# A change to a kernel

A Trainium2 kernel in raw Bass. Each change is traced through the code before it is run; then its result is given, and at the end why.

## The inputs

From the reference program:

~~~python
D_MODEL = 1024
BATCH = 1
SEQ = 256
DEPTH = 1
RET_HEADS = 4
RET_DK = 64
RET_DV = 128
RET_CHUNK = 128
RET_THETA = 10000.0
MOBA_HEADS = 8
MOBA_DH = 64
MOBA_BLOCK = 256
MOBA_TOPK = 3
MOBA_Q_CHUNK = 16
ROPE_THETA = 500000.0
ROPE_DIM = MOBA_DH // 4
RET_QK_W = RET_HEADS * RET_DK
RET_V_W = RET_HEADS * RET_DV
MOBA_W = MOBA_HEADS * MOBA_DH
D_MIX = RET_V_W + MOBA_W
D_IN = 2 * RET_QK_W + 2 * RET_V_W + 3 * MOBA_W
SPLITS = [int(v) for v in np.cumsum([RET_QK_W, RET_QK_W, RET_V_W, RET_V_W, MOBA_W, MOBA_W])]
N_EXPERTS = 32
TOP_K = 4
D_EXPERT = D_MODEL
SWIGLU_LIMIT = 7.0
SWIGLU_ALPHA = 1.702
MOE_BLOCK = 256
RMS_EPS = 1e-5
GN_EPS = 1e-6
NEG_INF = -1e30
kernel_name = "hybrid_retention_moba_moe_layer"
_drawn_inputs = setup_inputs
def setup_inputs(seed: int = 0) -> dict:
    key = jax.random.key(seed)
    ks = jax.random.split(key, 13)
    f32 = jnp.float32
    nrm = lambda k, shape, scale: jax.random.normal(k, shape, f32) * scale
    return {
        "x": nrm(ks[0], (BATCH, SEQ, D_MODEL), 1.0),
        "norm1_w": 1.0 + nrm(ks[1], (DEPTH, D_MODEL), 0.02),
        "w_in": nrm(ks[2], (DEPTH, D_MODEL, D_IN), D_MODEL ** -0.5),
        "ret_norm_w": 1.0 + nrm(ks[3], (DEPTH, RET_V_W), 0.02),
        "w_out": nrm(ks[4], (DEPTH, D_MIX, D_MODEL), D_MIX ** -0.5),
        "norm2_w": 1.0 + nrm(ks[5], (DEPTH, D_MODEL), 0.02),
        "w_router": nrm(ks[6], (DEPTH, D_MODEL, N_EXPERTS), D_MODEL ** -0.5),
        "b_router": nrm(ks[7], (DEPTH, N_EXPERTS), 0.01),
        "w1": nrm(ks[8], (DEPTH, N_EXPERTS, D_MODEL, 2 * D_EXPERT), D_MODEL ** -0.5),
        "b1": nrm(ks[9], (DEPTH, N_EXPERTS, 2 * D_EXPERT), 0.01),
        "w2": nrm(ks[10], (DEPTH, N_EXPERTS, D_EXPERT, D_MODEL), D_EXPERT ** -0.5),
        "b2": nrm(ks[11], (DEPTH, N_EXPERTS, D_MODEL), 0.01),
        "final_norm_w": 1.0 + nrm(ks[12], (D_MODEL,), 0.02),
    }
def setup_inputs(seed=0):
    import zlib
    import numpy as np
    out = dict(_drawn_inputs(seed))
    spreads = {}
    factors = {'b1': 8.0, 'b2': 8.0, 'final_norm_w': 2.884}
    for name, (base, spread) in spreads.items():
        noise = np.random.default_rng([zlib.crc32(name.encode()), seed]).standard_normal(out[name].shape)
        drawn = base * np.exp(spread * noise) if base else spread * noise
        out[name] = jnp.asarray(drawn.astype(out[name].dtype))
    for name, factor in factors.items():
        out[name] = (out[name] * factor).astype(out[name].dtype)
    return out
~~~

## The kernel

This version passes the check below. Parts that the changes do not touch are left out, as marked.

~~~python
import concourse.bass as bass
from concourse import mybir
from contextlib import ExitStack
F32 = mybir.dt.float32
BF16 = mybir.dt.bfloat16
I32 = mybir.dt.int32
ALU = mybir.AluOpType
ACT = mybir.ActivationFunctionType
AX = mybir.AxisListType
P = 128
SEQ = 256
T = SEQ // P
D = 1024
C = D // P
RET_HEADS, RET_DK, RET_DV = 4, 64, 128
MOBA_HEADS, MOBA_DH, MOBA_ROPE = 8, 64, 16
D_IN = 3072
E = 32
TOPK = 4
F = 1024
SLOTS = 64
ROUNDS = SEQ // SLOTS
BANK = 512
LIMIT, ALPHA = 7.0, 1.702
RMS_EPS, GN_EPS = 1e-5, 1e-6
SLOTS_1M = 24
SLOT_COLS = 2048
PAIRS = SLOTS_1M // 2
WIN_COLS = SLOT_COLS // C
# ... lines 30 to 32 left out
W1_CHUNKS = C // 2
W2_CHUNKS = C // 4
STEP_CHUNKS = W1_CHUNKS + W2_CHUNKS
ROUND_CHUNKS = E * STEP_CHUNKS
PEEL = 7
UNROLL = 12
# ... lines 39 to 45 stand in the diff
WARM_TOPK, WARM_PLACE = 24, 16
WARM_X, WARM_WIN = 26, 12
DGE_SCRATCH = 1024
RQ, RK, RV, RG, MQ, MK, MV = 0, 256, 512, 1024, 1536, 2048, 2560
CHUNK_COL = [MQ, MK, MQ + 256, MK + 256, MV, MV + 256, RQ, RK, RV, RV + 256, RG, RG + 256]
FIRST_ORDER = [0, 1, 2, 3, 4, 5, 10, 11, 6, 8, 7, 9]
WOUT_ORDER = [2, 3, 0, 1]
KEPT_PARTS = [("ident", P), ("slot", 2 * SLOTS), ("row", E)]
HEAD_PARTS = [("before", P), ("causal", P), ("decay", RET_HEADS * SEQ), ("ret_cos", T * RET_DK), ("ret_sin", T * RET_DK),
# ... lines 55 to 58 left out
def col(e):
    return slice(e, e + 1) if isinstance(e, int) else bass.ds(e, 1)
def half_cols(half):
    return slice(half * BANK, (half + 1) * BANK)
def local_expert(i, j):
    return i * UNROLL + j
def step_chunks(j):
    return W1_CHUNKS if j == 0 else W2_CHUNKS if j == E else STEP_CHUNKS
def down_chunk(j, k):
    return k if j == E else k - W1_CHUNKS
def place_in_stream(j, k):
    return k if j == 0 else j * STEP_CHUNKS - W2_CHUNKS + k
def pair_of(j, k):
# ... lines 72 to 78 stand in the diff
    x_v = x.rearrange("b (t p) d -> p (b t) d", p=P)
    out_v = out.rearrange("b (t p) d -> p (b t) d", p=P)
    win_v = w_in.rearrange("l (c p) n -> p (l c) n", p=P)
    wout_v = w_out.rearrange("l (c p) n -> p (l c) n", p=P)
    w1_v = w1.rearrange("l e (q p s) n -> (l e) q p (s n)", p=P, s=2)
    w2_v = w2.rearrange("l e (q p s) n -> (l e) q p (s n)", p=P, s=4)
    ctx = ExitStack()
    with ctx:
        def sb(name, shape, dt=F32):
            return ctx.enter_context(nc.sbuf_tensor(name, shape, dt))
        def sem(name):
            return ctx.enter_context(nc.semaphore(name))
        ctx.enter_context(nc.allow_non_contiguous_dma(reason="norm weights, one element per partition and tile"))
        PS = ctx.enter_context(nc.psum_tensor("PS", [P, 8 * BANK], F32))
        def bank(b, n=1):
            return PS[:, b * BANK:(b + n) * BANK]
        ring = sb("ring", [P, SLOTS_1M, SLOT_COLS])
        cst = sb("cst", [P, KEPT_COLS])
        resid = sb("resid", [P, T, D])
        work = sb("work", [P, 12 * SEQ + 5 * SEQ])
# ... lines 99 to 106 left out
        stat = sb("stat", [P, 64])
# ... lines 108 to 128 left out
        ident, before, causal = (c_at[n] for n in ("ident", "before", "causal"))
# ... lines 130 to 146 left out
        qkT = work[:, 0:12 * SEQ].rearrange("p (i n) -> p i n", n=SEQ)
        prob = work[:, 3072:3840].rearrange("p (s n) -> p s n", s=2)
        n1_rows = work[0:C, 3072:3200]
        probT = ring[:, HEAD_CHUNKS + 6, 0:768].rearrange("p (s n) -> p s n", s=2)
        decayed = prob
        retw = ring[:, HEAD_CHUNKS + 6, 768:1280]
        ret = nat[:, :, RQ:RQ + 512]
        h2T = work[:, 0:2048].rearrange("p (t c n) -> p t c n", t=T, c=C)
        lT = work[:, 3072:3328].rearrange("p (t n) -> p t n", t=T)
        b1_sb = work[0:2 * E, 3328:4352]
        b2_sb = work[2 * E:3 * E, 3328:4352]
        dump = work[:, 2048:2048 + D]
        dump_end = work[:, 1280:1280 + D]
        fnw = ring[:, 2 * (ROUND_CHUNKS % PAIRS), 0:D]
        gh = work[:, 0:512].rearrange("p (c s) -> p c s", c=C)
        pick = work[:, 512:640].rearrange("p (t s) -> p t s", t=T)
        pickg = work[:, 640:896].rearrange("p (t s) -> p t s", t=T)
        putb = work[:, 896:1152]
        bsel = work[0:2 * E, 1152:1216]
        g_sb = work[:, 1280:1792]
# ... lines 167 to 178 stand in the diff
        cst_in = sem("cst_in")
        ident_in = sem("ident_in")
        n1w_in = sem("n1w_in")
        n1wT_done = sem("n1wT_done")
        win0_in = sem("win0_in")
        small_in = sem("small_in")
        fnw_in = sem("fnw_in")
# ... lines 186 to 191 left out
        sumsq_ready = sem("sumsq_ready")
        var_ready = sem("var_ready")
        std_ready = sem("std_ready")
        rstd_ready = sem("rstd_ready")
# ... lines 196 to 237 left out
        pick_ready = sem("pick_ready")
        pickg_ready = sem("pickg_ready")
        put_done = sem("put_done")
        put_ready = sem("put_ready")
# ... lines 242 to 248 left out
        gh_ready = sem("gh_ready")
        gate_ready = sem("gate_ready")
        lin_ready = sem("lin_ready")
        glin_ready = sem("glin_ready")
        sig_ready = sem("sig_ready")
        act_ready = sem("act_ready")
# ... lines 255 to 260 stand in the diff
        def run_experts(eng, step, r):
            for j in range(PEEL):
                step(r, 0, j)
            with eng.Fori(0, ITERS) as i:
                for j in range(PEEL, PEEL + UNROLL):
                    step(r, i, j)
            step(r, 0, LAST)
            step(r, 0, E)
        def up_done(j, n):
            return n * STEP_CHUNKS + (HEAD_CHUNKS + (W1_CHUNKS if j == 0 else W1_CHUNKS - W2_CHUNKS))
        def down_done(j, n):
            return n * STEP_CHUNKS + (HEAD_CHUNKS + (0 if j == E else W1_CHUNKS))
        block = ctx.enter_context(nc.Block())
        @block.sync
        def _(sp):
            def load_win(j, c0, c1, done):
                dst = ring[:, j, :].rearrange("p (c n) -> p c n", c=C)
                cols = slice(CHUNK_COL[j], CHUNK_COL[j] + WIN_COLS)
                sp.dma_start(dst[:, c0:c1, :], win_v[:, c0:c1, cols]).then_inc(done, 16)
            for half in range(2):
                sp.dma_start(resid[:, 0, half_cols(half)], x_v[:, 0, half_cols(half)]).then_inc(x_in[half], 16)
            load_win(0, 0, C // 2, win0_in)
            sp.dma_start(resid[:, 1, :], x_v[:, 1, :]).then_inc(x_in[2], 16)
            load_win(0, C // 2, C, head_full[0])
            load_win(1, 0, C, head_full[1])
            sp.dma_start(head_cst, consts[:, KEPT_COLS:]).then_inc(cst_in, 16)
            for j in range(2, WIN_CHUNKS):
                load_win(j, 0, C, head_full[j])
            for j, pair in enumerate(WOUT_ORDER):
                s = WIN_CHUNKS + j
                dst = ring[:, s, :].rearrange("p (c n) -> p c n", c=2)
                sp.dma_start(dst, wout_v[:, 2 * pair:2 * pair + 2, :]).then_inc(head_full[s], 16)
            sp.dma_start(cst[:, P:], consts[:, P:KEPT_COLS]).then_inc(small_in, 16)
            for q in range(C // 2):
                sp.dma_start(n2w[:, 2 * q:2 * q + 2], norm2_w[0, 2 * q * P:2 * (q + 1) * P]
                             .rearrange("(p s) -> p s", s=2)).then_inc(small_in, 16)
            sp.dma_start(retw, ret_norm_w.broadcast_to([P, 512])).then_inc(retw_in, 16)
            sp.dma_start(brb, b_router.broadcast_to([P, E])).then_inc(small_in, 16)
            sp.dma_start(wr.rearrange("p (q s) n -> p q (s n)", s=2),
                         w_router.rearrange("l (q p s) n -> p (l q) (s n)", p=P, s=2)).then_inc(small_in, 16)
# ... lines 301 to 307 stand in the diff
            for g in FIRST_ORDER:
                if g == 10:
                    sp.wait_ge(decayed_ready, RET_HEADS)
                    sp.wait_ge(chunk_used, WIN_CHUNKS)
                elif g == 11:
                    sp.wait_ge(probT_ready, MOBA_HEADS)
                    sp.wait_ge(pv_done, 4)
                    sp.wait_ge(ret_done, RET_HEADS)
                    for v in range(2):
                        sp.dma_start(b1_sb[v * E:(v + 1) * E, :], b1[0, :, v * F:(v + 1) * F]).then_inc(late_in, 16)
                    sp.dma_start(b2_sb, b2[0, :, :]).then_inc(late_in, 16)
                    sp.wait_ge(gated, T)
                elif g == 8:
                    sp.wait_ge(retT_done, 2)
                else:
                    sp.wait_ge(chunk_used, min(2 * g + 2, HEAD_CHUNKS))
# ... lines 324 to 327 left out
            def step_loads(r, i, j):
                for k in range(step_chunks(j)):
                    g = place_in_stream(j, k)
                    if g < PAIRS:
                        if isinstance(r, int):
                            continue
                        sp.wait_ge(chunk_used, r * ROUND_CHUNKS + HEAD_CHUNKS)
                    else:
                        sp.wait_ge(chunk_used, r * ROUND_CHUNKS + i * (UNROLL * STEP_CHUNKS)
                                   + (HEAD_CHUNKS + g - PAIRS + 1))
                    load(r, i, j, k)
            run_experts(sp, step_loads, 0)
            sp.wait_ge(most_ready, 1)
            most_v = sp.value_load(most_i[0:1, 0:1], min_val=0, max_val=SEQ)
            with sp.If(most_v > SLOTS):
                with sp.Fori(1, ROUNDS) as r:
                    run_experts(sp, step_loads, r)
                sp.wait_ge(chunk_used, ROUNDS * ROUND_CHUNKS + HEAD_CHUNKS)
# ... lines 346 to 353 stand in the diff
        def _(act):
            act.dma_start(ident, consts[:, 0:P]).then_inc(ident_in, 16)
            act.dma_start(n1_rows, norm1_w.rearrange("l (c p) -> (l c) p", p=P)).then_inc(n1w_in, 16)
            act.wait_ge(warm, 1)
            nc.scalar.activation(stat[:, 63:64], stat[:, 62:63], ACT.Sqrt)
            for t in range(T):
# ... lines 360 to 362 left out
                if t:
                    act.wait_ge(sumsq_ready, t)
                nc.scalar.activation(work[:, 0:D], resid[:, t, :], ACT.Square, scale=1.0 / 32.0,
                                     accum_out=stat[:, t:t + 1]).then_inc(sumsq_ready, 1)
            act.wait_ge(var_ready, 1)
            nc.scalar.activation(stat[:, 4:6], stat[:, 2:4], ACT.Sqrt).then_inc(std_ready, 1)
            def take_proj(j):
                act.wait_ge(chunk_used, j + 1)
                c0 = CHUNK_COL[j]
                for t in range(T):
                    ins = nc.scalar.activation(nat[:, t, c0:c0 + WIN_COLS],
                                               bank(4 + j % 2)[:, t * WIN_COLS:(t + 1) * WIN_COLS], ACT.Copy,
                                               scale=stat[:, 6 + t:7 + t])
                ins.then_inc(nat_ready, 1)
            def exps(g):
                for h in (2 * g, 2 * g + 1):
                    act.wait_ge(negmax_ready, h + 1)
                    for t, (a, b) in enumerate(((0, P), (P, 3 * P))):
                        nc.scalar.activation(prob[:, h % 2, a:b], prob[:, h % 2, a:b], ACT.Exp,
                                             bias=stat[:, 8 + 2 * (h % 2) + t:9 + 2 * (h % 2) + t],
                                             scale=MOBA_DH ** -0.5,
                                             accum_out=stat[:, 12 + 2 * (h % 2) + t:13 + 2 * (h % 2) + t]
                                             ).then_inc(exp_ready, 1)
            act.wait_ge(rstd_ready, 1)
# ... lines 387 to 402 left out
            nc.scalar.activation(gn_rstd[:, :], gn_rstd[:, :], ACT.Sqrt).then_inc(gnstd_ready, 1)
            for t in range(T):
                if t == 1:
                    for b in range(2):
                        act.wait_ge(h2T_done, b + 1)
                        nc.scalar.activation(h2T[:, 0, 4 * b:4 * b + 4, :], bank(b).rearrange("p (c n) -> p c n", c=4),
                                             ACT.Copy).then_inc(h2T0_ready, 1)
                act.wait_ge(x2_ready, t + 1)
                act.wait_ge(sumsq_ready, T + t)
                nc.scalar.activation(dump, resid[:, t, :], ACT.Square, scale=1.0 / 32.0,
                                     accum_out=stat[:, t:t + 1]).then_inc(sumsq_ready, 1)
                act.wait_ge(var_ready, 2 + t)
                nc.scalar.activation(stat[:, 4 + t:5 + t], stat[:, 2 + t:3 + t], ACT.Sqrt).then_inc(std_ready, 1)
            for t in range(T):
                act.wait_ge(top_ready, 1)
                nc.scalar.activation(expl[:, t, :], logits[:, t, 0:E], ACT.Exp,
                                     bias=stat[:, 20 + t:21 + t]).then_inc(topexp_ready, 1)
            def take_rows(n):
# ... lines 421 to 423 left out
                nc.scalar.activation(gx, bank(4), ACT.Copy).then_inc(rows_ready, 1)
            def expert_act(r, i, j):
                n = r * E + local_expert(i, j)
                if j < E:
                    act.wait_ge(gate_ready, n + 1)
# ... lines 429 to 434 stand in the diff
                if j < E:
                    act.wait_ge(actT_done, n + 1)
                    nc.scalar.activation(aT, bank(5).rearrange("p (c n) -> p c n", c=4), ACT.Copy
                                         ).then_inc(actT_ready, 1)
            run_experts(act, expert_act, 0)
            act.wait_ge(most_ready, 1)
            most_v = act.value_load(most_i[0:1, 0:1], min_val=0, max_val=SEQ)
            with act.If(most_v > SLOTS):
# ... lines 443 to 459 stand in the diff
            def link(ins):
                steps[0] += 1
                ins.then_inc(dve_step, 1)
                dve.wait_ge(dve_step, steps[0])
            nc.vector.memset(ones_w[:, :], 1.0).then_inc(warm_w_ready, 1)
            nc.vector.memset(stat[:, 62:63], 1.0).then_inc(warm, 1)
            link(nc.vector.memset(logits, -SENTINEL))
            def w_cols(w, c0):
                return w[:, c0:c0 + 4].unsqueeze(2).broadcast_to([P, 4, P])
            dve.wait_ge(n1wT_done, 1)
            link(nc.vector.tensor_copy(n1w[:, :], bank(6)[:, 0:C]))
            for b in range(4):
                t, c0 = b // 2, 4 * (b % 2)
                dve.wait_ge(xT_done, b + 1)
                nc.vector.tensor_tensor(hT[:, t, c0:c0 + 4, :], bank(b).rearrange("p (c n) -> p c n", c=4),
                                        w_cols(n1w, c0), ALU.mult).then_inc(hT_ready, 1)
            dve.wait_ge(sumsq_ready, T)
            nc.vector.tensor_scalar(stat[:, 2:4], stat[:, 0:2], RMS_EPS, None, ALU.add).then_inc(var_ready, 1)
            dve.wait_ge(std_ready, 1)
            nc.vector.reciprocal(stat[:, 6:8], stat[:, 4:6]).then_inc(rstd_ready, 1)
# ... lines 480 to 482 left out
            def rope(j):
# ... lines 484 to 491 left out
                for t in range(T):
# ... lines 493 to 500 left out
                    ins = nc.vector.tensor_tensor(v[:, :, 0:dim], v[:, :, 0:dim], swapped, ALU.add)
# ... lines 502 to 508 left out
            def mask_max(g):
                for h in (2 * g, 2 * g + 1):
# ... lines 511 to 522 left out
                    nc.vector.tensor_scalar(stat[:, 8 + 2 * (h % 2):10 + 2 * (h % 2)], m, -MOBA_DH ** -0.5, None,
                                            ALU.mult).then_inc(negmax_ready, 1)
            def normalise(g):
                for h in (2 * g, 2 * g + 1):
# ... lines 527 to 532 left out
                    nc.vector.tensor_scalar(prob[:, h % 2, P:3 * P], prob[:, h % 2, P:3 * P], r[:, 1:2], None,
                                            ALU.mult).then_inc(prob_ready, 1)
# ... lines 535 to 539 left out
            def take_pv(g):
                dve.wait_ge(pv_done, g + 1)
                nc.vector.tensor_copy(mixT[:, 4 + g, :], bank(3)[:, 0:SEQ]).then_inc(pv_taken, 1)
# ... lines 543 to 570 left out
            for h in range(RET_HEADS):
# ... lines 572 to 576 left out
                nc.vector.tensor_tensor(decayed[:, h % 2, SEQ:SEQ + P], s[:, SEQ:SEQ + P], decay[:, h, 0:P],
                                        ALU.mult).then_inc(decayed_ready, 1)
# ... lines 579 to 581 left out
            for t in range(T):
                link(nc.vector.tensor_tensor(nat[:, t, RG:RG + 512], nat[:, t, RG:RG + 512], gsig[:, t, :], ALU.mult))
                ins = nc.vector.tensor_tensor(nat[:, t, RG:RG + 512], nat[:, t, RG:RG + 512], retw, ALU.mult)
# ... lines 585 to 595 left out
            nc.vector.tensor_scalar(gn_rstd[:, :], gn[:, :, 1], GN_EPS, None, ALU.add).then_inc(gnvar_ready, 1)
            dve.wait_ge(gnstd_ready, 1)
            link(nc.vector.reciprocal(gn_rstd[:, :], gn_rstd[:, :]))
            for t in range(T):
# ... lines 600 to 605 left out
                nc.vector.tensor_tensor(ret[:, t, :], ret[:, t, :], nat[:, t, RG:RG + 512],
                                        ALU.mult).then_inc(ret_ready, 1)
# ... lines 608 to 612 left out
            nc.vector.tensor_tensor(wr, wr, n2w[:, :].unsqueeze(2).broadcast_to([P, C, E]),
                                    ALU.mult).then_inc(wr_ready, 1)
            def rms_var(t):
                dve.wait_ge(sumsq_ready, T + t + 1)
                nc.vector.tensor_scalar(stat[:, 2 + t:3 + t], stat[:, t:t + 1], RMS_EPS, None,
                                        ALU.add).then_inc(var_ready, 1)
# ... lines 619 to 625 left out
            nc.vector.tensor_tensor(resid[:, 0, :], resid[:, 0, :], bank(2, 2), ALU.add).then_inc(x2_ready, 1)
            rms_var(0)
            rms_reciprocal(0)
            dve.wait_ge(chunk_used, HEAD_CHUNKS)
            nc.vector.tensor_tensor(resid[:, 1, :], resid[:, 1, :], bank(6, 2), ALU.add).then_inc(x2_ready, 1)
# ... lines 631 to 638 left out
            for t in range(T):
                dve.wait_ge(logits_done, t + 1)
                ins = nc.vector.scalar_tensor_tensor(logits[:, t, 0:E], bank(LOGIT_BANK[t])[:, 0:E],
# ... lines 642 to 646 left out
            nc.vector.tensor_scalar(stat[:, 20:22], top[:, :, 0], -1.0, None, ALU.mult).then_inc(top_ready, 1)
# ... lines 648 to 659 left out
            def make_pick(e):
                for t in range(T):
                    ins = nc.vector.tensor_scalar(pick[:, t, :], slot_id[:, 0:SLOTS], place[:, t, col(e)],
                                                  stat[:, 6 + t:7 + t], ALU.is_equal, ALU.mult)
                ins.then_inc(pick_ready, 1)
            def make_pickg(e):
                for t in range(T):
                    ins = nc.vector.tensor_scalar(pickg[:, t, :], slot_id, place[:, t, col(e)], gates[:, t, col(e)],
                                                  ALU.is_equal, ALU.mult)
# ... lines 669 to 672 left out
            def take_gather(n):
                dve.wait_ge(gather_done, n)
                nc.vector.tensor_tensor(gh.rearrange("p (h c) s -> p h c s", h=2),
                                        bank(4).rearrange("p (c h s) -> p h c s", c=4, h=2),
                                        n2w[:, :].rearrange("p (h c) -> p h c", h=2).unsqueeze(3)
                                        .broadcast_to([P, 2, 4, SLOTS]), ALU.mult).then_inc(gh_ready, 1)
# ... lines 679 to 689 stand in the diff
                    make_bsel(e + 1)
                    if j > 0 or not isinstance(r, int):
                        dve.wait_ge(rows_done, n)
                    make_pick(e + 1)
                dve.wait_ge(chunk_used, up_done(j, n))
                nc.vector.tensor_scalar(g_sb, bank(0), LIMIT, None, ALU.min).then_inc(gate_ready, 1)
                nc.vector.tensor_scalar(a_sb, bank(1), LIMIT, -LIMIT, ALU.min, ALU.max).then_inc(lin_ready, 1)
                dve.wait_ge(gate_ready, n + 1)
                dve.wait_ge(lin_ready, n + 1)
                nc.vector.scalar_tensor_tensor(a_sb, a_sb, 1.0, g_sb, ALU.add, ALU.mult).then_inc(glin_ready, 1)
# ... lines 700 to 707 stand in the diff
                link(nc.vector.scalar_tensor_tensor(gates[:, t, 0:E], marked[:, t, 0:E], SENTINEL, expl[:, t, :],
                                                    ALU.is_equal, ALU.mult))
                link(nc.vector.reduce_sum(stat[:, 24 + t:25 + t], gates[:, t, 0:E], AX.X))
                link(nc.vector.reciprocal(stat[:, 26 + t:27 + t], stat[:, 24 + t:25 + t]))
                link(nc.vector.tensor_scalar(gates[:, t, 0:E], gates[:, t, 0:E], stat[:, 26 + t:27 + t], None, ALU.mult))
            def take_gather0(half):
                dve.wait_ge(gather0_done, half + 1)
                return nc.vector.tensor_tensor(gh[:, 4 * half:4 * half + 4, :],
                                               bank(4 + half)[:, 0:4 * SLOTS].rearrange("p (c s) -> p c s", c=4),
                                               n2w[:, 4 * half:4 * half + 4].unsqueeze(2).broadcast_to([P, 4, SLOTS]),
                                               ALU.mult)
# ... lines 719 to 723 left out
            take_gather0(1).then_inc(gh_ready, 1)
# ... lines 725 to 727 left out
            nc.vector.tensor_copy(gatesT, bank(7)[0:E, 0:SEQ]).then_inc(gatesT_ready, 1)
            run_experts(dve, expert_dve, 0)
            most_v = dve.value_load(most_i[0:1, 0:1], min_val=0, max_val=SEQ)
            with dve.If(most_v > SLOTS):
                with dve.Fori(1, ROUNDS) as r:
                    dve.wait_ge(pick_ready, r * E)
                    dve.wait_ge(pickg_ready, r * E)
                    nc.vector.tensor_scalar(place[:, :, :], place[:, :, :], -float(SLOTS), None,
                                            ALU.add).then_inc(place_ready, 1)
                    dve.wait_ge(place_ready, r)
                    dve.wait_ge(bias_done, r * E)
                    make_pick(0)
                    make_bsel(0)
                    take_gather(r * E)
# ... lines 742 to 773 stand in the diff
            def keep_warm(times):
                for _ in range(times):
                    mm(bank(5)[:, 0:P], ones_w[:, :], ones_w[:, :], start=True, stop=True)
            pe.wait_ge(warm_w_ready, 1)
            keep_warm(WARM_X)
            pe.wait_ge(ident_in, 16)
            def transpose_x(t, half):
                pe.wait_ge(x_in[half if t == 0 else 2], 16)
                for c in range(4):
                    cols = slice((4 * half + c) * P, (4 * half + c + 1) * P)
                    last = nc.tensor.transpose(bank(2 * t + half)[:, c * P:(c + 1) * P], resid[:, t, cols], ident)
# ... lines 785 to 787 left out
            nc.tensor.transpose(bank(6)[:, 0:C], n1_rows, ident[0:C, 0:C]).then_inc(n1wT_done, 1)
# ... lines 789 to 796 left out
            def project(j):
# ... lines 798 to 802 left out
                last.then_inc(chunk_used, 1)
            def project_first():
# ... lines 805 to 813 left out
                project_part(0, 1, 0, C).then_inc(chunk_used, 1)
# ... lines 815 to 823 left out
            def scores(g):
                pair = (2 * g, 2 * g + 1)
                rows = [slice(0, 64), slice(64, 128)]
# ... lines 827 to 831 left out
                for h in pair:
                    q, k = qkT[rows[h % 2], 4 + h // 2, :], qkT[rows[h % 2], 8 + h // 2, :]
                    mm(bank(h % 2)[:, P:3 * P], q[:, P:SEQ], k, start=True, stop=True).then_inc(score_done, 1)
# ... lines 835 to 863 left out
            def ret_v(h):
                pe.wait_ge(decayed_ready, h + 1)
                cols = slice(h * RET_DV, (h + 1) * RET_DV)
# ... lines 867 to 915 left out
            def transpose_ret():
                pe.wait_ge(nat_ready, WIN_CHUNKS)
                pe.wait_ge(ret_ready, T)
                for i in range(2):
                    for a in range(2):
                        for t in range(T):
                            cols = (2 * i + a) * P
# ... lines 923 to 926 left out
            for s, pair in enumerate(WOUT_ORDER[0:2]):
# ... lines 928 to 936 left out
                last.then_inc(chunk_used, 1)
# ... lines 938 to 940 left out
            for t in range(T):
                for s in (2, 3):
                    for c in (2 * WOUT_ORDER[s], 2 * WOUT_ORDER[s] + 1):
                        last = wout(s, c, t)
                    if t == T - 1:
                        last.then_inc(chunk_used, 1)
# ... lines 947 to 955 left out
            for t in range(T):
                pe.wait_ge((h2T0_ready, h2T1_ready)[t], 2)
                for c in range(C):
                    g = c % 4
                    last = mm(bank(LT_BANK[t])[g * E:(g + 1) * E, 0:P], wr[:, c, :], h2T[:, t, c, :],
# ... lines 961 to 963 left out
            for t in range(T):
                pe.wait_ge(lT_ready, t + 1)
                mm(bank(LOGIT_BANK[t])[:, 0:E], lT[:, t, :], row_id, start=True, stop=True).then_inc(logits_done, 1)
            keep_warm(WARM_TOPK)
            pe.wait_ge(member_ready, 1)
            mm(bank(2)[:, 0:E], before_w[:, :], member[:, 0, :], start=True, stop=True)
            mm(bank(2)[:, E:2 * E], ones_w[:, :], member[:, 0, :], start=True, stop=False)
            mm(bank(2)[:, E:2 * E], before_w[:, :], member[:, 1, :], start=False, stop=True)
# ... lines 972 to 981 stand in the diff
                    last = mm(out, x_cols(t, c), pick[:, t, :], start=(t == 0), stop=(t == T - 1))
                return last
            def gather_rows(n):
                pe.wait_ge(pick_ready, n + 1)
                for t in range(T):
                    for half in range(2):
                        last = mm(bank(4)[64 * half:64 * half + 64, :], pick[:, t, :], resid[:, t, half_cols(half)],
                                  start=(t == 0), stop=(t == T - 1))
                last.then_inc(rows_done, 1)
            def bias(n):
                pe.wait_ge(bsel_ready, n + 1)
                for v in range(2):
                    for half in range(2):
                        last = mm(bank(v)[64 * half:64 * half + 64, :], bsel[v * E:(v + 1) * E, :],
                                  b1_sb[v * E:(v + 1) * E, half * BANK:(half + 1) * BANK], start=True, stop=False)
                last.then_inc(bias_done, 1)
            def turn_rows(n):
                pe.wait_ge(rows_ready, n)
                gx_v = gx.rearrange("p (q i s) -> p q s i", q=2, s=2)
# ... lines 1001 to 1011 stand in the diff
                for q in range(W1_CHUNKS):
                    d = pair_of(j, q)
                    pe.wait_ge(pair_full[d], pair_count(r, i, j, q))
                    if first and q == W1_CHUNKS // 2:
                        pe.wait_ge(gh_ready, 1)
                        transpose_gates()
                    for c in (2 * q, 2 * q + 1):
                        for v in range(2):
                            for half in range(2):
                                last = mm(bank(v)[64 * half:64 * half + 64, :], gh[:, c, :],
# ... lines 1022 to 1048 stand in the diff
                    pe.wait_ge(gh_ready, n + 1)
# ... lines 1050 to 1080 stand in the diff
                    last = nc.tensor.transpose(bank(7)[0:E, t * P:(t + 1) * P], gates[:, t, 0:E], ident)
                last.then_inc(gatesT_done, 1)
            def add_down_bias():
                pe.wait_ge(gatesT_ready, 1)
                for t in range(T):
                    for half in range(2):
                        mm(bank(2 + 4 * t + half), gatesT[:, t * P:(t + 1) * P], b2_sb[:, half * BANK:(half + 1) * BANK],
                           start=False, stop=False, skip_group_check=True)
            pe.wait_ge(pick_ready, 1)
# ... lines 1090 to 1093 left out
            pe.wait_ge(late_in, 48)
            bias(0)
            run_experts(pe, expert_pe, 0)
            most_v = pe.value_load(most_i[0:1, 0:1], min_val=0, max_val=SEQ)
# ... lines 1098 to 1103 stand in the diff
                    turn_rows(r * E)
                    run_experts(pe, expert_pe, r)
def constants():
    import numpy as np
    f = np.float32
    p = np.arange(P)
    part = {}
    part["ident"] = np.eye(P)
    part["before"] = p[:, None] < p[None, :]
    part["causal"] = np.where(p[None, :] <= p[:, None], 0.0, -1e30)
    log_g = np.log1p(-np.exp2(f(-5.0) - np.arange(RET_HEADS, dtype=f)))
    rel = (np.arange(SEQ)[None, :] - p[:, None]).astype(f)
    dec = np.where(rel >= 0, np.exp(log_g[:, None, None] * np.maximum(rel, 0)), 0) * f(RET_DK ** -0.5)
    part["decay"] = dec.transpose(1, 0, 2).reshape(P, -1)
    part["slot"] = np.tile(np.arange(SLOTS), (P, 2))
    part["row"] = p[:, None] % E == np.arange(E)[None, :]
    for name, dim, theta in (("ret", RET_DK, 10000.0), ("moba", MOBA_ROPE, 500000.0)):
        half = dim // 2
# ... lines 1122 to 1124 left out
        for which, tab in (("cos", np.concatenate([cos, cos], 1)), ("sin", np.concatenate([-sin, sin], 1))):
# ... lines 1126 to 1143 left out
~~~

## The check

Each version is built for the chip and then run in the instruction-level simulator with its race detector on. The run must end, and the outputs must be finite and agree with the reference within bounds. A version can fail by a data race, a semaphore race, a deadlock, NaN or inf, wrong values, a read of memory that it has not written, or a refusal by the build. The simulator fills memory that was never written with NaN and refuses most reads of bytes that still belong to an earlier tile.

## Change 1, to the kernel above

~~~diff
--- before.py
+++ after.py
@@ -39,7 +39,8 @@
 ITERS = (E - PEEL - 1) // UNROLL
 TURNS = UNROLL * STEP_CHUNKS // PAIRS
 LAST = E - 1
-BIAS_STEP = 3
+BIAS_STEP, RESID_STEP = 3, 6
+LAST_PARTS = [(0, 2), (2, 3), (3, 4)]
 assert PEEL + ITERS * UNROLL + 1 == E and TURNS * PAIRS == UNROLL * STEP_CHUNKS
 SENTINEL = 3.0e38
 LT_BANK, LOGIT_BANK = (3, 0), (1, 4)
@@ -72,7 +73,7 @@
     return place_in_stream(j, k) % PAIRS
 def pair_count(r, i, j, k):
     g = place_in_stream(j, k)
-    per_round = len(range(g % PAIRS, ROUND_CHUNKS, PAIRS))
+    per_round = len(range(g % PAIRS, ROUND_CHUNKS - 1, PAIRS))
     return 16 * (r * per_round + i * TURNS + (g // PAIRS + 1))
 def layer_kernel(nc, x, norm1_w, w_in, ret_norm_w, w_out, norm2_w, w_router, b_router,
                  w1, b1, w2, b2, final_norm_w, consts, out):
@@ -167,12 +168,16 @@
         a_sb = work[:, 1792:2304]
         s_sb = work[:, 2304:2816]
         aT = work[:, 2816:3328].rearrange("p (c n) -> p c n", c=4)
+        aT_last = s_sb.rearrange("p (c n) -> p c n", c=4)
+        put_last = a_sb[:, 0:256]
+        y_last = g_sb
         gx = g_sb
         y_sb = late[:, :]
         scr = sb("scr", [P, 256])
         gsig = nat[:, :, MK:MK + 512]
         gatesT = scr[2 * E:3 * E, 0:SEQ]
         head_full = [sem(f"head_full{s}") for s in range(HEAD_CHUNKS)]
+        last_in = [sem(f"last_in{k}") for k in range(len(LAST_PARTS))]
         pair_full = [sem(f"pair_full{d}") for d in range(PAIRS)]
         chunk_used = sem("chunk_used")
         x_in = [sem(f"x_in{k}") for k in range(T + 1)]
@@ -255,6 +260,8 @@
         actT_done = sem("actT_done")
         actT_ready = sem("actT_ready")
         y_ready = sem("y_ready")
+        fnw_mixed = sem("fnw_mixed")
+        scaled = sem("scaled")
         combined = sem("combined")
         final_ready = sem("final_ready")
         out_ready = sem("out_ready")
@@ -301,7 +308,10 @@
             def load(r, i, j, k):
                 e, d = local_expert(i, j), pair_of(j, k)
                 dst = ring[:, 2 * d:2 * d + 2, :].rearrange("p a n -> p (a n)")
-                if j < E and k < W1_CHUNKS:
+                if j == E and k == W2_CHUNKS - 1:
+                    for part, (a, b) in enumerate(LAST_PARTS):
+                        sp.dma_start(dst[:, a * D:b * D], w2_v[e - 1, k, :, a * D:b * D]).then_inc(last_in[part], 16)
+                elif j < E and k < W1_CHUNKS:
                     sp.dma_start(dst, w1_v[e, k, :, :]).then_inc(pair_full[d], 16)
                 else:
                     sp.dma_start(dst, w2_v[e - 1, down_chunk(j, k), :, :]).then_inc(pair_full[d], 16)
@@ -346,8 +356,8 @@
             sp.wait_ge(chunk_used, ROUND_CHUNKS + HEAD_CHUNKS - PAIRS + 1)
             sp.dma_start(fnw, final_norm_w.rearrange("(a n) -> a n", a=1).broadcast_to([P, D])).then_inc(fnw_in, 16)
             for k in range(2 * T):
-                t, cols = k // 2, half_cols(k % 2)
-                sp.wait_ge(out_ready, k + 1)
+                t, cols = k % 2, half_cols(k // 2)
+                sp.wait_ge((scaled, out_ready)[t], k // 2 + 1)
                 sp.dma_start(out_v[:, t, cols], resid[:, t, cols]).then_inc(out_done, 16)
             sp.wait_ge(out_done, 16 * 2 * T)
         @block.scalar
@@ -429,6 +439,18 @@
                     nc.scalar.activation(s_sb, g_sb, ACT.Sigmoid, scale=ALPHA).then_inc(sig_ready, 1)
                 if j < LAST:
                     take_rows(n + 1)
+                if j == LAST:
+                    act.wait_ge(actT_done, n + 1)
+                    nc.scalar.activation(aT_last, bank(4).rearrange("p (c n) -> p c n", c=4), ACT.Copy
+                                         ).then_inc(actT_ready, 1)
+                    act.wait_ge(chunk_used, down_done(j, n))
+                    nc.scalar.activation(y_sb, bank(5), ACT.Copy).then_inc(y_ready, 1)
+                    return
+                if j == E:
+                    nc.scalar.activation(stat[:, 61:62], stat[:, 62:63], ACT.Sqrt)
+                    act.wait_ge(chunk_used, down_done(j, n))
+                    nc.scalar.activation(y_last, bank(1), ACT.Copy).then_inc(y_ready, 1)
+                    return
                 if j > 0:
                     act.wait_ge(chunk_used, down_done(j, n))
                     nc.scalar.activation(y_sb, bank(5), ACT.Copy).then_inc(y_ready, 1)
@@ -443,17 +465,19 @@
                 with act.Fori(1, ROUNDS) as r:
                     take_rows(r * E)
                     run_experts(act, expert_act, r)
-            nc.scalar.activation(stat[:, 61:62], stat[:, 62:63], ACT.Sqrt)
-            def final_std(t):
+                act.wait_ge(combined, 4 * ROUNDS * E)
+            for t in range(T):
+                act.wait_ge(combined, 4 * E - 2 + 2 * t)
+                nc.scalar.activation(dump_end, bank(2 + 4 * t, 2), ACT.Square, scale=1.0 / 32.0,
+                                     accum_out=stat[:, 32 + t:33 + t]).then_inc(sumsq_ready, 1)
+            for t in range(T):
                 act.wait_ge(var_ready, 4 + t)
                 nc.scalar.activation(stat[:, 4 + t:5 + t], stat[:, 2 + t:3 + t], ACT.Sqrt).then_inc(std_ready, 1)
-            for k in range(2 * T):
-                act.wait_ge(final_ready, k + 1)
-                act.wait_ge(sumsq_ready, 2 * T + k)
-                nc.scalar.activation(dump_end[:, 0:BANK], resid[:, k // 2, half_cols(k % 2)], ACT.Square,
-                                     scale=1.0 / 32.0, accum_out=stat[:, 32 + k:33 + k]).then_inc(sumsq_ready, 1)
-                if k >= 2:
-                    final_std(k - 2)
+            act.wait_ge(fnw_mixed, 1)
+            act.wait_ge(rstd_ready, 2)
+            for half in range(2):
+                nc.scalar.activation(resid[:, 0, half_cols(half)], resid[:, 0, half_cols(half)], ACT.Copy,
+                                     scale=stat[:, 6:7]).then_inc(scaled, 1)
         @block.vector
         def _(dve):
             steps = [0]
@@ -679,11 +703,14 @@
             def take_put(n):
                 dve.wait_ge(put_done, n)
                 nc.vector.tensor_copy(putb, bank(4)[:, 0:SEQ]).then_inc(put_ready, 1)
+            def take_last_put(n):
+                dve.wait_ge(put_done, n)
+                nc.vector.tensor_copy(put_last, bank(0)[:, 0:SEQ]).then_inc(put_ready, 1)
             def expert_dve(r, i, j):
+                e = local_expert(i, j)
+                n = r * E + e
                 if j == E:
                     return
-                e = local_expert(i, j)
-                n = r * E + e
                 make_pickg(e)
                 if j < LAST:
                     dve.wait_ge(bias_done, n + 1)
@@ -700,8 +727,10 @@
                 dve.wait_ge(glin_ready, n + 1)
                 dve.wait_ge(sig_ready, n + 1)
                 nc.vector.tensor_tensor(a_sb, a_sb, s_sb, ALU.mult).then_inc(act_ready, 1)
-                if j < LAST:
-                    take_gather(n + 1)
+                if j == LAST:
+                    take_last_put(n + 1)
+                    return
+                take_gather(n + 1)
                 take_put(n + 1)
             def softmax(t):
                 dve.wait_ge(topexp_ready, t + 1)
@@ -742,32 +771,22 @@
                     run_experts(dve, expert_dve, r)
                 dve.wait_ge(combined, 4 * ROUNDS * E)
             def final_var(t):
-                dve.wait_ge(sumsq_ready, 2 * T + 2 * t + 2)
-                nc.vector.tensor_scalar(stat[:, 2 + t:3 + t], stat[:, 32 + 2 * t:33 + 2 * t], RMS_EPS,
-                                        stat[:, 33 + 2 * t:34 + 2 * t], ALU.add, ALU.add).then_inc(var_ready, 1)
-            def final_reciprocal(t):
+                dve.wait_ge(sumsq_ready, 2 * T + t + 1)
+                nc.vector.tensor_scalar(stat[:, 2 + t:3 + t], stat[:, 32 + t:33 + t], RMS_EPS, None,
+                                        ALU.add).then_inc(var_ready, 1)
+            dve.wait_ge(pick_ready, E)
+            dve.wait_ge(fnw_in, 16)
+            final_var(0)
+            nc.vector.tensor_tensor(resid[:, 0, :], bank(2, 2), fnw, ALU.mult).then_inc(fnw_mixed, 1)
+            final_var(1)
+            for t in range(T):
                 dve.wait_ge(std_ready, 4 + t)
-                link(nc.vector.reciprocal(stat[:, 6 + t:7 + t], stat[:, 4 + t:5 + t]))
-            def final_norm(t, half):
+                nc.vector.reciprocal(stat[:, 6 + t:7 + t], stat[:, 4 + t:5 + t]).then_inc(rstd_ready, 1)
+            dve.wait_ge(rstd_ready, 3)
+            for half in range(2):
                 cols = half_cols(half)
-                nc.vector.scalar_tensor_tensor(resid[:, t, cols], resid[:, t, cols], stat[:, 6 + t:7 + t],
-                                               fnw[:, cols], ALU.mult, ALU.mult).then_inc(out_ready, 1)
-            dve.wait_ge(pick_ready, E)
-            for k in range(2 * T):
-                t, half = k // 2, k % 2
-                dve.wait_ge(combined, 4 * E - 3 + k)
-                nc.vector.tensor_tensor(resid[:, t, half_cols(half)], resid[:, t, half_cols(half)],
-                                        bank(2 + 4 * t + half), ALU.add).then_inc(final_ready, 1)
-                if k == 2:
-                    final_var(0)
-            final_reciprocal(0)
-            dve.wait_ge(fnw_in, 16)
-            final_norm(0, 0)
-            final_var(1)
-            final_norm(0, 1)
-            final_reciprocal(1)
-            final_norm(1, 0)
-            final_norm(1, 1)
+                nc.vector.scalar_tensor_tensor(resid[:, 1, cols], bank(6 + half), stat[:, 7:8], fnw[:, cols],
+                                               ALU.mult, ALU.mult).then_inc(out_ready, 1)
         @block.tensor
         def _(pe):
             mm = nc.tensor.matmul
@@ -972,10 +991,10 @@
             mm(bank(2)[:, 2 * E:3 * E], ones_w[:, :], member[:, 0, :], start=True, stop=False)
             mm(bank(2)[:, 2 * E:3 * E], ones_w[:, :], member[:, 1, :], start=False, stop=True).then_inc(prefix_done, 1)
             keep_warm(WARM_PLACE)
-            def put_transposes(n):
+            def put_transposes(n, out):
                 pe.wait_ge(pickg_ready, n)
                 for t in range(T):
-                    last = nc.tensor.transpose(bank(4)[:, t * P:(t + 1) * P], pickg[:, t, :], ident)
+                    last = nc.tensor.transpose(out[:, t * P:(t + 1) * P], pickg[:, t, :], ident)
                 last.then_inc(put_done, 1)
             def gather_tile(out, c):
                 for t in range(T):
@@ -1001,11 +1020,11 @@
                 for c in range(4):
                     last = nc.tensor.transpose(bank(4)[:, c * P:(c + 1) * P], gx_v[:, c // 2, c % 2, :], ident)
                 last.then_inc(gather_done, 1)
-            def combine(n, start=False):
-                for t in range(T):
+            def combine(put, y, tiles, start=False):
+                for t in tiles:
                     for half in range(2):
                         rows = slice(64 * half, 64 * half + 64)
-                        last = mm(bank(2 + 4 * t + half), putb[rows, t * P:(t + 1) * P], y_sb[rows, :],
+                        last = mm(bank(2 + 4 * t + half), put[rows, t * P:(t + 1) * P], y[rows, :],
                                   start=start, stop=False, skip_group_check=True)
                         last.then_inc(combined, 1)
             def up(r, i, j, first):
@@ -1022,27 +1041,56 @@
                                           ring[:, 2 * d + c % 2, v * F + half * BANK:v * F + (half + 1) * BANK],
                                           start=False, stop=(c == C - 1))
                     last.then_inc(chunk_used, 1)
-            def down(r, i, j):
-                for k in range(step_chunks(j) - W2_CHUNKS, step_chunks(j)):
-                    d, h = pair_of(j, k), down_chunk(j, k)
-                    pe.wait_ge(pair_full[d], pair_count(r, i, j, k))
-                    for c in range(4):
-                        for half in range(2):
-                            cols = (c % 2) * D + half * BANK
-                            last = mm(bank(5)[64 * half:64 * half + 64, :], aT[:, c, 64 * h:64 * h + 64],
-                                      ring[:, 2 * d + c // 2, cols:cols + BANK],
-                                      start=(h == 0 and c == 0), stop=(h == 1 and c == 3))
-                    last.then_inc(chunk_used, 1)
+            def down_part(j, k, c0, c1, aT_n, out):
+                d, h = pair_of(j, k), down_chunk(j, k)
+                for c in range(c0, c1):
+                    for half in range(2):
+                        cols = (c % 2) * D + half * BANK
+                        last = mm(out[64 * half:64 * half + 64, :], aT_n[:, c, 64 * h:64 * h + 64],
+                                  ring[:, 2 * d + c // 2, cols:cols + BANK],
+                                  start=(h == 0 and c == 0), stop=(h == 1 and c == 3))
+                return last
+            def down(r, i, j, k):
+                pe.wait_ge(pair_full[pair_of(j, k)], pair_count(r, i, j, k))
+                aT_n, out = (aT_last, bank(1)) if j == E else (aT, bank(5))
+                down_part(j, k, 0, 4, aT_n, out).then_inc(chunk_used, 1)
+            def turn_act(n, out):
+                pe.wait_ge(act_ready, n + 1)
+                a_v = a_sb.rearrange("p (i s) -> p s i", s=4)
+                for c in range(4):
+                    last = nc.tensor.transpose(out[:, c * P:(c + 1) * P], a_v[:, c, :], ident)
+                last.then_inc(actT_done, 1)
+            def last_step(r, i):
+                n = r * E + LAST
+                pe.wait_ge(gh_ready, n + 1)
+                up(r, i, LAST, False)
+                pe.wait_ge(put_ready, n)
+                pe.wait_ge(actT_ready, n)
+                down(r, i, LAST, W1_CHUNKS)
+                turn_act(n, bank(4))
+                put_transposes(n + 1, bank(0))
+                down(r, i, LAST, W1_CHUNKS + 1)
+            def end_step(r, i):
+                n = r * E + E
+                pe.wait_ge(y_ready, n - 1)
+                combine(putb, y_sb, (0,))
+                pe.wait_ge(actT_ready, n)
+                down(r, i, E, 0)
+                for part, (c0, c1) in enumerate(LAST_PARTS):
+                    pe.wait_ge(last_in[part], 16 * (r + 1))
+                    last = down_part(E, 1, c0, c1, aT_last, bank(1))
+                last.then_inc(chunk_used, 1)
+                combine(putb, y_sb, (1,))
+                pe.wait_ge(put_ready, n)
+                pe.wait_ge(y_ready, n)
+                combine(put_last, y_last, (0, 1))
             def expert_pe(r, i, j):
+                if j == LAST:
+                    return last_step(r, i)
+                if j == E:
+                    return end_step(r, i)
                 n = r * E + local_expert(i, j)
                 first = isinstance(r, int) and j == 0
-                if j == E:
-                    pe.wait_ge(actT_ready, n)
-                    down(r, i, j)
-                    pe.wait_ge(put_ready, n)
-                    pe.wait_ge(y_ready, n)
-                    combine(n)
-                    return
                 if first:
                     pe.wait_ge(gh0_ready, 1)
                 else:
@@ -1050,31 +1098,32 @@
                 up(r, i, j, first)
                 if j > 0:
                     pe.wait_ge(put_ready, n)
-                if j < LAST:
-                    gather_rows(n + 1)
-                    pe.wait_ge(lin_ready, n + 1)
-                    bias(n + 1)
+                gather_rows(n + 1)
+                pe.wait_ge(lin_ready, n + 1)
+                bias(n + 1)
                 if j > 0:
                     pe.wait_ge(actT_ready, n)
-                    down(r, i, j)
-                if j < LAST:
-                    turn_rows(n + 1)
-                pe.wait_ge(act_ready, n + 1)
+                    for k in range(W1_CHUNKS, STEP_CHUNKS):
+                        down(r, i, j, k)
+                turn_rows(n + 1)
                 if j > 0:
                     pe.wait_ge(y_ready, n)
-                a_v = a_sb.rearrange("p (i s) -> p s i", s=4)
-                for c in range(4):
-                    last = nc.tensor.transpose(bank(5)[:, c * P:(c + 1) * P], a_v[:, c, :], ident)
-                last.then_inc(actT_done, 1)
+                turn_act(n, bank(5))
                 if j > 0:
                     if isinstance(r, int) and j == 1:
                         pe.wait_ge(gatesT_ready, 1)
-                    combine(n, isinstance(r, int) and j == 1)
+                    combine(putb, y_sb, (0, 1), isinstance(r, int) and j == 1)
                 if isinstance(r, int) and j == BIAS_STEP:
                     add_down_bias()
-                if j < LAST:
-                    pe.wait_ge(gh_ready, n + 2)
-                put_transposes(n + 1)
+                if isinstance(r, int) and j == RESID_STEP:
+                    add_resid()
+                pe.wait_ge(gh_ready, n + 2)
+                put_transposes(n + 1, bank(4))
+            def add_resid():
+                for t in range(T):
+                    for half in range(2):
+                        mm(bank(2 + 4 * t + half), ident, resid[:, t, half_cols(half)],
+                           start=False, stop=False, skip_group_check=True)
             def transpose_gates():
                 pe.wait_ge(most_ready, 1)
                 for t in range(T):
@@ -1098,6 +1147,7 @@
             with pe.If(most_v > SLOTS):
                 with pe.Fori(1, ROUNDS) as r:
                     pe.wait_ge(put_ready, r * E)
+                    pe.wait_ge(y_ready, r * E)
                     gather_rows(r * E)
                     pe.wait_ge(lin_ready, r * E)
                     bias(r * E)
~~~

### Trace

1. The diff, hunk by hunk.
 - Constants: `RESID_STEP`, `LAST_PARTS`.
 - `pair_count`: `per_round` counts `ROUND_CHUNKS - 1`.
 - Names: `aT_last` on `s_sb`, `put_last` on `a_sb[:, 0:256]`, `y_last` on `g_sb`; semaphores `last_in`, `fnw_mixed`, `scaled`.
 - SP: the last w2 chunk loads in three parts; the output stores change order and waits.
 - ACT: new branches for `LAST` and `E`; new final section squaring PSUM into `dump_end`, and scaling `resid[:, 0]`.
 - DVE: `take_last_put` from bank 0; new final section reading banks 2, 3, 6, 7.
 - PE: `put_transposes`, `combine`, `down` take operands; new `last_step`, `end_step`; `add_resid` into banks 2, 3, 6, 7; an extra `y_ready` wait in later rounds.

2. Chunk counts. W1 is 4, W2 is 2, STEP 6, ROUND 192, PAIRS 12. `place_in_stream(31, k)` is 184 to 189; for j = E it is 190 and 191. Chunk 191 has d = 11 and goes to `last_in`, so pair 11 receives `range(11, 191, 12)`, which is 15 loads a round; the others receive 16. In the loop, i adds TURNS = 6 per trip. The new `per_round` agrees. `last_in[part]` gets 16 per round, and PE waits for `16 * (r + 1)`. The columns of each part are `a*D:b*D` of a four-wide row block, and `down_part(E, 1, c0, c1, ...)` reads exactly c0..c1. This closes.

3. `chunk_used`. `last_step` gives 4 + 2, `end_step` 1 + 1, so the round total is 192. HEAD_CHUNKS is 16 (12 + 4). ACT at LAST waits `down_done(31, 31)` = 186 + 16 + 4 = 206, which is 190 consumed chunks, so expert 30's down is complete in bank 5. At E it waits 208, all 192. `fnw` lies in pair 0 and waits for chunk 180, the last one in that pair. Closed.

4. Buffers at LAST. Is `s_sb` still read when ACT writes `aT_last`? DVE's product `nc.vector.tensor_tensor(a_sb, a_sb, s_sb, ALU.mult)` gives `act_ready`; PE waits for it in `turn_act`, then gives `actT_done`, on which ACT waits. Bank 4 was last read by DVE for put 31, and `pe.wait_ge(put_ready, n)` precedes. Bank 0, for the transposes of pickg, was read by `gate_ready`'s instruction, which precedes `act_ready`. `put_last` overwrites `a_sb` after `put_done` 32; PE's reads of `a_sb` came earlier in its queue, and the Trainium skill's TensorE page has matmuls complete in program order. Closed.

5. Is `y_last` (`g_sb`) free? At LAST its readers are the DVE glin instruction and ACT's own sigmoid; both precede `act_ready`, and ACT waits on PE's later `chunk_used` 208. Bank 1 for the last down: DVE's read at `lin_ready` precedes `act_ready`, waited by PE. Closed.

6. Counts on `y_ready` and `put_ready`. ACT gives `y_ready` for j = 1 to 30, then LAST, then E: 32. `end_step` waits 31, then 32. `put_ready` reaches 31 from `take_put` and 32 from `take_last_put`. No cycle: DVE needs `put_done` 32, which PE issues before its second down chunk.

7. `add_resid` at j = 6, which lies in the peel (j 0 to 6), for integer r only. The start=True combine was at j = 1, banks 2, 3, 6, 7, full bank each, so start=False adds. `ident` is `P` columns and `resid` 512 columns; legal, and one addition per bank. `resid` is not written again until the final section.

8. `combined` in round 0. Steps j = 1 to 30 call `combine(putb, y_sb, (0, 1), ...)`, 4 increments each: 120. `end_step`: `combine(putb, y_sb, (0,))` to 122, `combine(putb, y_sb, (1,))` to 124, `combine(put_last, y_last, (0, 1))`: tile 0 to 126, tile 1 to 128.
 ACT waits `4 * E - 2 + 2 * t`: 126 for t = 0, 128 for t = 1. For the PSUM read of banks 2 and 3 that is exact: tile 0 has its full sum, and PE is by then on banks 6 and 7.

9. What does the t = 0 square write? `nc.scalar.activation(dump_end, bank(2 + 4 * t, 2), ACT.Square, ...)` with `dump_end = work[:, 1280:1280 + D]`, columns 1280 to 2303. `g_sb = work[:, 1280:1792]` is `y_last`. `a_sb = work[:, 1792:2304]`, so `put_last` is 1792 to 2047. Both lie inside `dump_end`.
 Who still reads them at combined = 126? The two matmuls of tile 1: `mm(bank(2 + 4 * t + half), put[rows, t * P:(t + 1) * P], y[rows, :], ...)` with t = 1, reading put_last columns 128 to 255 (work 1920 to 2047) and all of `y_last`. They bring 127 and 128.

10. Does something else hold ACT back? Its preceding waits are `chunk_used` 208 and `most_ready`. PE gives 208 before the second combine pair. ACT then writes `y_last` itself, and its only later waits outside the If before this square are for `most_ready` and for 126. The added `act.wait_ge(combined, 4 * ROUNDS * E)` stands at the If's level, after the inner loop, so it runs only when some expert has more than 64 tokens. With 256 tokens and 4 of 32 experts, the mean load is 32; the printed inputs draw router weights evenly, so more than 64 is improbable. On the ordinary path nothing orders ACT's write after the tile 1 matmuls: a write-after-read overlap in SBUF. The old code wrote `dump_end` only after DVE had added sums to `resid`, and its operands `putb` (896 to 1151) and `y_sb` (`late`) lay outside that range.

11. Remaining places, briefly. `sumsq_ready` stands at 4 before the end, so DVE waits 5 and 6; `var_ready` and `std_ready` stand at 3, waits 4 and 5. DVE reads bank 2 and 3 after ACT's square of them. `resid[:, 0]` is scaled by ACT after `fnw_mixed`, and `rstd_ready` 2 covers stat column 6. `rms_reciprocal` is left out, so whether it raises `rstd_ready` cannot be confirmed. DVE's one PSUM input per instruction is legal. SP stores tile 0 on `scaled`, tile 1 on `out_ready`, both per half.

12. Weighing. The counts, waits and bank handovers close. The overlap of steps 9 and 10 does not: the tile 0 square may overwrite `put_last` and `y_last` while two matmuls read them. It needs no special timing for a race detector, since no ordering exists between the two accesses. Had it gone unnoticed, the second tile's values could be wrong, but the unordered access is met first. The forecast is a data race in SBUF on `work` columns 1280 to 2047.

Verdict before the run: it fails with a data race (chance of passing: 5 in 100).

### Result

The version failed with a data race.

~~~text
RaceCondition: Single-core race (core 0)
WRITE(work) without proper synchronization with prior op READ(work) which is PE instruction #2737, but this WRITE is only synchronized with PE instructions through #2736.
Prior Instruction I-6813 :  PE Matmult out=[dt.float32@PS_set+3072:[[4096, 128], [1, 512]]] in=[dt.float32@work_set+1280:[[4352, 64], [1, 512]], dt.float32@work_set+1920:[[4352, 64], [1, 128]]] start_tensor_calc=False stop_tensor_calc=False tile_size=(64, 128) tile_position=(0, 0)  update:S[combined]++1
Current Instruction I-2404 : ACT Activation wait:S[combined]>=126 out=[dt.float32@work_set+1280:[[4352, 128], [1, 1024]], dt.float32@stat_set+32:[[64, 128], [1, 1]]] in=[dt.float32@PS_set+1024:[[4096, 128], [1, 1024]], 0, 0.03125, 0] func=ActivationFunctionType.Square  update:S[sumsq_ready]++1
~~~

## Trying a fix

Steps 9 and 10 found this: PE #2737 reads `work_set+1280` (`y_last`) and `+1920` (`put_last`), while ACT's square, released at `combined>=126`, writes 1024 columns from 1280. Moving `dump_end` to 2048 clears both operands and keeps the early square; an added `sumsq_ready` wait orders the two squares' dumps.

~~~diff
--- before.py
+++ after.py
@@ -158,5 +158,5 @@
         b2_sb = work[2 * E:3 * E, 3328:4352]
         dump = work[:, 2048:2048 + D]
-        dump_end = work[:, 1280:1280 + D]
+        dump_end = work[:, 2048:2048 + D]
         fnw = ring[:, 2 * (ROUND_CHUNKS % PAIRS), 0:D]
         gh = work[:, 0:512].rearrange("p (c s) -> p c s", c=C)
@@ -469,4 +469,5 @@
             for t in range(T):
                 act.wait_ge(combined, 4 * E - 2 + 2 * t)
+                act.wait_ge(sumsq_ready, 2 * T + t)
                 nc.scalar.activation(dump_end, bank(2 + 4 * t, 2), ACT.Square, scale=1.0 / 32.0,
                                      accum_out=stat[:, 32 + t:33 + t]).then_inc(sumsq_ready, 1)
~~~

Columns 2048 to 3071 hold the upper half of `a_sb`, `aT_last` and part of `aT`; PE's last reads of them precede `combined` 126. `put_last` ends at 2047. The added waits ask for 4 and 5 on `sumsq_ready`, which ACT's own earlier squares supply, so no cycle arises. The remaining risk is a fault in the final section that the race hid, above all `rstd_ready`, since `rms_reciprocal` is left out. Chance of passing: 86 in 100.

The patched version passed the check.

The run confirms that the first Square no longer meets the tile 1 matmuls' operands; the patched version was not run on a chip. It cures the fault and keeps the early Square at 126. The `sumsq_ready` wait adds nothing at 4 and orders the two scratch writes at 5; no run tested it alone. The `rstd_ready` worry rested on left-out lines; the run passed without a change there.

## Why change 1 failed

A wait for a partial count by itself orders a write only after the reads behind that count; scratch outputs need this as much as results do. Before the change the last combine read `putb` and `y_sb`, and ACT's final Squares waited for `final_ready`, raised after DVE had waited on `combined`. The Trainium skill's overview calls unsynchronised access by independent engines a real hazard, so a chip could store wrong values.

The trace in hindsight. Steps 8 to 10 decided it, with the count and the buffers that the message then showed. Step 12's range, columns 1280 to 2047, is too wide: the tile 1 matmuls do not read 1792 to 1919, whose last reads, by tile 0, the count of 126 covers.

One omission: step 11 passed over both Squares writing one `dump_end` with no wait that orders the two writes, where the old code had `act.wait_ge(sumsq_ready, 2 * T + k)`. The patched version restores such a wait; no run showed that overlap alone failing.

Step 10's "improbable" was a guess about the drawn inputs. The first result shows that the wait for `4 * ROUNDS * E` = 512 inside the If did not protect this Square. Step 10's remark that `y_sb` lies outside the range rests on the unprinted definition of `late`, and step 11 left `rms_reciprocal` open; the patched version changes neither.

To carry over. When a change moves a last step's operands into reused scratch and makes a consumer wait for a partial count, check every byte the consumer writes, throwaway outputs included, against the operands still being read past that count.
